# A change to a kernel

A Trainium2 kernel in Tile. Each change is traced through the code before it is run; then its result is given, and at the end why.

## The inputs

From the reference program:

~~~python
D_MODEL = 1024
BATCH = 1
SEQ = 512
DEPTH = 2
DEC_BATCH = 1
DEC_SEQ = 256
PAST_LEN = 128
GRID_W = 64
HEAD_DIM = 64
NA_HEADS = 8
NA_WIDTH = NA_HEADS * HEAD_DIM
NA_WIN_H_MAX = 8
NA_WIN_W = 16
GQA_Q_HEADS = 8
GQA_KV_HEADS = 2
GQA_Q_WIDTH = GQA_Q_HEADS * HEAD_DIM
GQA_KV_WIDTH = GQA_KV_HEADS * HEAD_DIM
ROPE_AXIS_DIM = HEAD_DIM // 2
ROPE_THETA = 10000.0
Q_BLOCK = 128
EPS = 1e-6
IN_SPLITS = (NA_WIDTH, NA_WIDTH, NA_WIDTH, NA_WIDTH,
             GQA_Q_WIDTH, GQA_KV_WIDTH, GQA_KV_WIDTH, GQA_Q_WIDTH,
             D_MODEL, D_MODEL)
D_IN = sum(IN_SPLITS)
kernel_name = "hybrid_natten_gqa_axial_encoder"
_drawn_inputs = setup_inputs
def setup_inputs(seed: int = 0) -> dict:
    key = jax.random.key(seed)
    ks = jax.random.split(key, 16)
    f32 = jnp.float32
    d = D_MODEL
    nrm = lambda k, shape: jax.random.normal(k, shape, dtype=f32)
    return {
        "x_prompt": nrm(ks[0], (BATCH, SEQ, d)),
        "x_sample": nrm(ks[1], (DEC_BATCH, DEC_SEQ, d)),
        "c_prompt": nrm(ks[2], (BATCH, d)),
        "c_sample": nrm(ks[3], (DEC_BATCH, d)),
        "norm_g": 1.0 + 0.02 * nrm(ks[4], (DEPTH, d)),
        "w_ada": nrm(ks[5], (DEPTH, d, 3 * d)) * (0.5 * d ** -0.5),
        "b_ada": 0.01 * nrm(ks[6], (DEPTH, 3 * d)),
        "w_in": nrm(ks[7], (DEPTH, d, D_IN)) * d ** -0.5,
        "b_gate": 0.01 * nrm(ks[8], (DEPTH, 2 * d)),
        "rpb": 0.02 * nrm(ks[9], (DEPTH, NA_HEADS, 2 * NA_WIN_H_MAX - 1, 2 * NA_WIN_W - 1)),
        "q_norm_g": 1.0 + 0.02 * nrm(ks[10], (DEPTH, HEAD_DIM)),
        "k_norm_g": 1.0 + 0.02 * nrm(ks[11], (DEPTH, HEAD_DIM)),
        "w_pa": nrm(ks[12], (DEPTH, NA_WIDTH, d)) * NA_WIDTH ** -0.5,
        "w_pb": nrm(ks[13], (DEPTH, GQA_Q_WIDTH, d)) * GQA_Q_WIDTH ** -0.5,
        "w_out": nrm(ks[14], (DEPTH, d, d)) * d ** -0.5,
        "final_g": 1.0 + 0.02 * nrm(ks[15], (d,)),
    }
def setup_inputs(seed=0):
    import zlib
    import numpy as np
    out = dict(_drawn_inputs(seed))
    spreads = {}
    factors = {'norm_g': 8.0,
     'b_ada': 8.0,
     'b_gate': 8.0,
     'rpb': 8.0,
     'q_norm_g': 8.0,
     'k_norm_g': 8.0,
     'final_g': 2.847}
    for name, (base, spread) in spreads.items():
        noise = np.random.default_rng([zlib.crc32(name.encode()), seed]).standard_normal(out[name].shape)
        drawn = base * np.exp(spread * noise) if base else spread * noise
        out[name] = __import__('jax').numpy.asarray(drawn.astype(out[name].dtype))
    for name, factor in factors.items():
        out[name] = (out[name] * factor).astype(out[name].dtype)
    return out
~~~

## The kernel

This version passes the check below. Parts that the changes do not touch are left out, as marked.

~~~python
from contextlib import ExitStack
import concourse.bass as bass
import concourse.tile as tile
from concourse import mybir
from concourse._compat import with_exitstack
F32 = mybir.dt.float32
F32R = mybir.dt.float32r
BF16 = mybir.dt.bfloat16
I32 = mybir.dt.int32
AF = mybir.ActivationFunctionType
ALU = mybir.AluOpType
AX = mybir.AxisListType
D = 1024
KC = 8
NP = 512
NS = 256
NT = NP + NS
DEPTH = 2
EPS = 1e-6
NGEN = 24
RPB_LEN = 1184
@with_exitstack
def trunk(ctx: ExitStack, tc: tile.TileContext, xT, wst, wad, vec, gain, trig, mask, eye, rpb, yT):
    nc = tc.nc
    A, V, G, T, S = nc.scalar, nc.vector, nc.gpsimd, nc.tensor, nc.sync
    const = ctx.enter_context(tc.tile_pool(name="const", bufs=1))
    hidp = ctx.enter_context(tc.tile_pool(name="hidp", bufs=1))
    wp = ctx.enter_context(tc.tile_pool(name="wp", bufs=2))
    vp = ctx.enter_context(tc.tile_pool(name="vp", bufs=2))
    genp = ctx.enter_context(tc.tile_pool(name="genp", bufs=1))
    ppool = ctx.enter_context(tc.tile_pool(name="ppool", bufs=4))
    ptp = ctx.enter_context(tc.tile_pool(name="ptp", bufs=2))
    up = ctx.enter_context(tc.tile_pool(name="up", bufs=1))
    bmp = ctx.enter_context(tc.tile_pool(name="bmp", bufs=2))
    smp = ctx.enter_context(tc.tile_pool(name="smp", bufs=6))
    drp = ctx.enter_context(tc.tile_pool(name="drp", bufs=1, space=bass.MemoryType.DRAM))
    ps_acc = ctx.enter_context(tc.tile_pool(name="ps_acc", bufs=3, space=bass.MemoryType.PSUM))
    ps_s = ctx.enter_context(tc.tile_pool(name="ps_s", bufs=2, space=bass.MemoryType.PSUM))
    ps_t = ctx.enter_context(tc.tile_pool(name="ps_t", bufs=2, space=bass.MemoryType.PSUM))
    ps_o = ctx.enter_context(tc.tile_pool(name="ps_o", bufs=1, space=bass.MemoryType.PSUM))
    ident = const.tile([128, 128], F32, name="ident")
    ones = const.tile([128, 128], F32, name="ones")
    masks = const.tile([128, 4, 256], BF16, name="masks")
    vecs = const.tile([128, 120], F32, name="vecs")
    cst = const.tile([128, 160], F32R, name="cst")
    csil = const.tile([128, 3, 16], F32, name="csil")
    ada_sc = const.tile([128, 8, 2], F32, name="ada_sc")
    ada_t = {}
    for l in range(DEPTH):
        for k in ("a", "shift", "gate"):
            ada_t[l, k] = const.tile([128, 8, 2], F32, name=f"ada_{k}{l}")
    bgh = const.tile([128, 32], F32, name="bgh")
    def v_c():
        return vecs[:, 0:16]
    def v_ng(l):
        return vecs[:, 16 + 8 * l:24 + 8 * l]
    def v_bada(l, s):
        o = 32 + 24 * l + 8 * s
        return vecs[:, o:o + 8]
    v_fg = vecs[:, 112:120]
    def pitch(ap):
        return ap.ap[0]
    def mm(out, lhsT, rhs, start, stop):
        T.matmul(out=out, lhsT=lhsT, rhs=rhs, start=start, stop=stop, skip_group_check=True)
    free = [f"g{i}" for i in range(NGEN)]
    owner = {}
    def galloc(shape, dtype, name):
        tag = free.pop(0)
        t = genp.tile(shape, dtype, tag=tag, name=name)
        owner[id(t)] = (tag, t)
        return t
    def gfree(t):
        tag, _ = owner.pop(id(t))
        free.append(tag)
# ... lines 75 to 81 left out
    srate = [0.5]
    def defer(k, fn):
        later.setdefault(step_no[0] + k, []).append(fn)
    def run_later():
        for fn in later.pop(step_no[0], []):
            fn()
    def slot_one():
        for fn in slots.pop(0):
            fn()
    def step(fn):
        fn()
        step_no[0] += 1
        run_later()
        if slots:
            credit[0] += rate[0]
            while credit[0] >= 1.0 and slots:
                credit[0] -= 1.0
                slot_one()
        else:
            credit[0] = 0.0
        if side:
            scredit[0] += srate[0]
            while scredit[0] >= 1.0 and side:
                scredit[0] -= 1.0
                side_one()
        else:
            scredit[0] = 0.0
    def side_one():
        for fn in side.pop(0):
            fn()
    def flush_later():
        while later:
            step_no[0] += 1
            run_later()
# ... lines 116 to 119 left out
    def w_load(upto):
        while loaded[0] < min(upto, n_half):
            i = loaded[0]
            r = wp.tile([128, 1024], F32, tag="raw", name="raw")
            S.dma_start(out=r, in_=wst[i])
            raws[i] = r
            loaded[0] += 1
# ... lines 127 to 129 left out
    def plan_chunk(name, nh):
        chunk_of[name] = (pos[0], nh)
        for k in range(nh):
            splits.append((name, k))
        pos[0] += nh
    done_split = [0]
    def split_one():
# ... lines 137 to 141 left out
        if k == 0:
            wts[name] = (
                wp.tile([128, 8, 256], F32R, tag="whi", name="whi"),
                wp.tile([128, 8, 256], F32R, tag="wlo", name="wlo"),
# ... lines 146 to 151 left out
        V.tensor_sub(out=lo[:, 4 * k:4 * k + 4, :], in0=rv, in1=h.bitcast(F32))
        done_split[0] += 1
        w_load(i + 3)
    def need_split(name):
        a, n = chunk_of[name]
        while done_split[0] < a + n:
            split_one()
    def ahead(name, at):
        a, n = chunk_of[name]
        nxt = a + n
        if done_split[0] <= nxt + 1 and done_split[0] >= nxt and nxt < len(splits):
            nm = splits[nxt][0]
            nn = chunk_of[nm][1]
            if done_split[0] < nxt + nn:
                split_one()
    hid = {}
    def make_hid(l, xs):
        rb = rms_bc(xs)
        pend = []
        for k in range(KC):
            x = xs[k]
            hi = hidp.tile([128, NT], F32R, tag=f"hh{k}", name=f"hh{k}")
            lo = hidp.tile([128, NT], F32R, tag=f"hl{k}", name=f"hl{k}")
# ... lines 175 to 186 left out
    def hid_lo(l, k, t1, hi, lo):
        for g, (o, n) in enumerate(((0, NP), (NP, NS))):
            V.scalar_tensor_tensor(
                out=lo[:, o:o + n], in0=t1[:, o:o + n], scalar=ada_t[l, "shift"][:, k, g:g + 1],
                in1=hi[:, o:o + n].bitcast(F32), op0=ALU.add, op1=ALU.subtract)
        gfree(t1)
    sq_state = {}
    def sumsq_add(k, x):
        if k == 0:
            a = galloc([128, NT], F32, "ssq")
            sq_state["a"] = a
            A.activation(out=a, in_=x, func=AF.Square)
        else:
            q = galloc([128, NT], F32, "sq")
            A.activation(out=q, in_=x, func=AF.Square)
            V.tensor_add(out=sq_state["a"], in0=sq_state["a"], in1=q)
            gfree(q)
    def newton(x, n):
        y = smp.tile([128, n], F32, tag=f"ny{n}", name="ny", bufs=1)
        a = smp.tile([128, n], F32, tag=f"na{n}", name="na", bufs=1)
        V.tensor_scalar(out=y.bitcast(I32), in0=x.bitcast(I32), scalar1=1, scalar2=None,
                        op0=ALU.logical_shift_right)
        V.tensor_scalar(out=y.bitcast(I32), in0=y.bitcast(I32), scalar1=-1, scalar2=0x5F3759DF,
                        op0=ALU.mult, op1=ALU.add)
        for _ in range(3):
            V.scalar_tensor_tensor(out=a, in0=y, scalar=-0.5, in1=y, op0=ALU.mult, op1=ALU.mult)
            V.tensor_mul(out=a, in0=a, in1=x)
            V.scalar_tensor_tensor(out=y, in0=a, scalar=1.5, in1=y, op0=ALU.add, op1=ALU.mult)
        return y
    fill = []
    def filler(n):
        for _ in range(n):
            if fill:
                for fn in fill.pop(0):
                    fn()
    def rms_bc(xs):
        acc = sq_state.pop("a")
        filler(3)
        ps = ps_t.tile([128, 6], F32, tag="t", name="ssps")
# ... lines 226 to 228 left out
        ms = smp.tile([128, 6], F32, tag="ms", name="ms")
        V.tensor_scalar(out=ms, in0=ps, scalar1=1.0 / D, scalar2=EPS, op0=ALU.mult, op1=ALU.add)
# ... lines 231 to 233 left out
        rb = [ps_s.tile([128, NP], F32, tag="s", name="rbp"), ps_s.tile([128, NS], F32, tag="s", name="rbs")]
        V.tensor_mul(out=dg, in0=ident.unsqueeze(1).to_broadcast([128, 6, 128]),
                     in1=r.unsqueeze(2).to_broadcast([128, 6, 128]))
# ... lines 237 to 246 left out
        dst = ada_t[l, key]
# ... lines 248 to 257 left out
        V.tensor_add(out=ada_sc, in0=src, in1=b)
# ... lines 259 to 263 left out
    def ada_rows(l, sec, i, acc, n):
        rows = smp.tile([4, 256], F32, tag="rows", name="rows", bufs=1)
        A.activation(out=rows[0:n, :], in_=acc[0:n, :], func=AF.Copy)
        return rows
    def ada_col(l, sec, i, rows, n):
        if i == 0:
            ada_cols[l, sec] = (const.tile([128, 8, 4], F32, tag="adacols", name="adacols", bufs=2), n)
        cols = ada_cols[l, sec][0]
        pt = ps_t.tile([128, 2, 4], F32, tag="t", name="adat")
        for m in range(2):
            T.transpose(pt[:, m, 0:n], rows[0:n, 128 * m:128 * m + 128], ident[0:n, 0:n])
        V.tensor_copy(out=cols[:, 2 * i:2 * i + 2, 0:n], in_=pt[:, :, 0:n])
        if i == 3:
            ada_fin(l, sec)
    def ada_slots(l, sec, split, alloc, free_, ahead_):
# ... lines 279 to 283 left out
        def load(k):
            raw[k] = alloc("raw", [128, 2, 256], F32)
            S.dma_start(out=raw[k], in_=wad[l, sec, k])
        def cut(k):
            h = alloc("hi", [128, 2, 256], F32R)
            lo = alloc("lo", [128, 2, 256], F32R)
            A.activation(out=h, in_=raw[k], func=AF.Copy)
            V.tensor_sub(out=lo, in0=raw[k], in1=h.bitcast(F32))
            free_(raw.pop(k))
            hl[k] = (h, lo)
        def mul(k):
            i, q = divmod(k, 4)
            if q == 0:
                cell[i] = ps_o.tile([128, 256], F32, tag="o", name="adap")
# ... lines 298 to 311 left out
        def rows_(i):
            cell[i, "r"] = ada_rows(l, sec, i, cell.pop(i), n)
        def col_(i):
            ada_col(l, sec, i, cell.pop((i, "r")), n)
# ... lines 316 to 324 left out
    def pool_alloc(kind, shape, dtype):
        if kind == "raw":
            return ppool.tile(shape, dtype, tag="p", name="adaraw")
        return ptp.tile(shape, dtype, tag="pth" if kind == "hi" else "ptl", name="adasplit")
    def gen_alloc(kind, shape, dtype):
        return galloc(shape, dtype, "ada" + kind)
    def token_chunk(name, evac, kouter=False):
        need_split(name)
        hi, lo = wts.pop(name)
        def mms(out, i, k, st):
            hh, hl = hid[k]
            sl = slice(128 * i, 128 * i + 128)
            mm(out, hh[:, sl], hi[:, k, :], st, False)
            mm(out, hh[:, sl], lo[:, k, :], False, False)
            mm(out, hl[:, sl], hi[:, k, :], False, k == KC - 1)
        if kouter:
            accs = [ps_acc.tile([128, 2, 256], F32, tag="acc", name="acct") for _ in range(3)]
            for k in range(KC):
                def f(k=k):
                    for i in range(6):
                        mms(accs[i // 2][:, i % 2, :], i, k, k == 0 and i % 2 == 0)
                    if k in (2, 4):
                        ahead(name, k)
                step(f)
            for b in range(3):
                evac(b, accs[b])
            return
        cur = {}
        for b in range(3):
            for j in range(4):
                def f(b=b, j=j):
                    if j == 0:
                        cur[b] = ps_acc.tile([128, 2, 256], F32, tag="acc", name="acct")
                    i = 2 * b + j // 2
                    for k in range(4 * (j % 2), 4 * (j % 2) + 4):
                        mms(cur[b][:, j // 2, :], i, k, k == 0 and j == 0)
                    if j == 3:
                        evac(b, cur[b])
                    if b == 0 and j == 2 or b == 1 and j == 1:
                        ahead(name, j)
                step(f)
    def feat_chunk(name, src, nk, evac, ksteps=2):
        need_split(name)
        hi, lo = wts.pop(name)
        cur = {}
        per = ksteps
        def mms(out, m, g, k, st):
            xh, xl = src[k]
            sl = slice(0, NP) if g == 0 else slice(NP, NT)
            ms = slice(128 * m, 128 * m + 128)
            mm(out, hi[:, k, ms], xh[:, sl], st, False)
            mm(out, hi[:, k, ms], xl[:, sl], False, False)
            mm(out, lo[:, k, ms], xh[:, sl], False, k == nk - 1)
        cnt = [0]
        for g in range(2):
            for m in range(2):
                kk = per * (1 + g)
                for k0 in range(0, nk, kk):
                    def f(g=g, m=m, k0=k0, kk=kk):
                        if k0 == 0:
                            if g == 0:
                                cur[m, 0] = ps_acc.tile([128, NP], F32, tag="acc", name="accp")
                            elif m == 0:
                                s_ = ps_acc.tile([128, 2, NS], F32, tag="acc", name="accs")
                                cur[0, 1] = s_[:, 0, :]
                                cur[1, 1] = s_[:, 1, :]
                        for k in range(k0, k0 + kk):
                            mms(cur[m, g], m, g, k, k == 0 and (g == 0 or m == 0))
                        if k0 + kk == nk:
                            if g == 0:
                                evac(m, 0, cur[m, 0])
                            elif m == 1:
                                evac(0, 1, cur[0, 1])
                                evac(1, 1, cur[1, 1])
                        cnt[0] += 1
                        if cnt[0] in (3, 6):
                            ahead(name, k0)
                    step(f)
    RNG = ((0, NP), (NP, NS))
    def evac_v(v4, b, acc):
        tiles = slice(2 * b, 2 * b + 2)
        vv = v4[:, tiles].rearrange("p t (r e) (u d) -> p (t r) (e u) d", e=2, u=2)
        base = v4[:, tiles]
        off = base.offset
        pp = pitch(base)
        hi_o = bass.AP(base.tensor, off, [pp, [256, 4], [192, 2], [1, 64]])
        lo_o = bass.AP(base.tensor, off + 64, [pp, [256, 4], [64, 2], [1, 64]])
        src = acc.rearrange("p t (r e d) -> p (t r) e d", e=2, d=64)
        A.activation(out=hi_o, in_=src, func=AF.Copy)
        V.tensor_sub(out=lo_o, in0=src, in1=hi_o.bitcast(F32))
    def evac_q(Q, hp, src, sl, fold=False, scale=0.125):
        p0 = 64 * hp
        p1 = 64 - p0
# ... lines 418 to 423 left out
        for s, a, b in pieces:
# ... lines 425 to 429 left out
            V.scalar_tensor_tensor(out=lo, in0=s, scalar=scale, in1=h.bitcast(F32), op0=ALU.mult, op1=ALU.subtract)
    def evac_k(Kh, Kl, hp, src, sl):
        p0 = 64 * hp
        p1 = 64 - p0
        h = Kh[p0:p0 + 64, sl]
        A.activation(out=h, in_=src[p0:p0 + 64], func=AF.Copy)
        A.activation(out=Kh[p1:p1 + 64, sl], in_=src[p0:p0 + 64], func=AF.Copy)
        V.tensor_sub(out=Kl[p0:p0 + 64, sl], in0=src[p0:p0 + 64], in1=h.bitcast(F32))
        V.tensor_sub(out=Kl[p1:p1 + 64, sl], in0=src[p0:p0 + 64], in1=h.bitcast(F32))
    def evac_o(dst, hp, op, o, n):
        p0 = 64 * hp
        p1 = 64 - p0
        tmp = smp.tile([128, NP], F32, tag="otmp", name="otmp", bufs=1)
        A.activation(out=tmp[p0:p0 + 64, 0:n], in_=op[p1:p1 + 64, 0:n], func=AF.Copy, scale=0.5)
        V.scalar_tensor_tensor(out=dst[p0:p0 + 64, o:o + n], in0=op[p0:p0 + 64, 0:n], scalar=0.5,
                               in1=tmp[p0:p0 + 64, 0:n], op0=ALU.mult, op1=ALU.add)
    def evac_pt(t):
        h = ptp.tile([128, 2, 256], F32R, tag="pth", name="pth")
        lo = ptp.tile([128, 2, 256], F32R, tag="ptl", name="ptl")
        A.activation(out=h, in_=t, func=AF.Copy)
        V.tensor_sub(out=lo, in0=t, in1=h.bitcast(F32))
        return h, lo
    def bm_build(l, h):
        U = up.tile([128, 1184], F32, tag="u", name="u")
# ... lines 454 to 456 left out
        bm = bmp.tile([128, 4, 256], F32, tag="bm", name="bm")
        pp = pitch(U)
        def pv(kc0, nk):
            return bass.AP(U.tensor, U.offset + 472 - 15 * kc0, [pp, [-15, nk], [-1, 8]])
        def sv(kk0, nk):
            return bass.AP(U.tensor, U.offset + 474 + 708 - 15 * kk0, [pp, [-15, nk], [-1, 4]])
        def add(o, mk, u, r):
            G.tensor_tensor(out=o.rearrange("p (c r) -> p c r", r=r), in0=u,
                            in1=mk.rearrange("p (c r) -> p c r", r=r), op=ALU.add)
# ... lines 466 to 473 left out
    def na_slots(l, h, base, Q, Kh, Kl, v4, dst, on_done, first):
        st = {}
        hp = h % 2
        hi4 = h % 4
        def at(k, fn):
            while len(slots_abs) <= base + k:
                slots_abs.append([])
            slots_abs[base + k].append(fn)
        def qk(i):
            if i >= 4:
                c = NP + 128 * (i - 4)
                return Q[:, c:c + 128], [K[:, NP:NT] for K in (Kh, Kl)]
            if i == 0:
                ks = [bass.AP(K.tensor, K.offset, [pitch(K), [384, 2], [1, 128]]) for K in (Kh, Kl)]
                return Q[:, 0:128], ks
            return Q[:, 128 * i:128 * i + 128], [K[:, 128 * (i - 1):128 * (i - 1) + 256] for K in (Kh, Kl)]
        def scores(u):
            sp = ps_s.tile([128, 2, 256], F32, tag="s", name="sp")
            for j in range(2):
                q, ks = qk(2 * u + j)
                mm(sp[:, j, :], q, ks[0], j == 0, False)
                mm(sp[:, j, :], q, ks[1], False, True)
            P = ppool.tile([128, 2, 256], F32, tag="p", name="p")
            ss = smp.tile([128, 8], F32, tag="ss", name="ss")
            bm = st["bm"]
            for j in range(2):
                bi = (1, 0, 0, 0, 2, 3)[2 * u + j]
                V.tensor_tensor_reduce(out=P[:, j, :], in0=sp[:, j, :], in1=bm[:, bi, :], scale=-1.0,
                                       scalar=3e38, op0=ALU.add, op1=ALU.min, accum_out=ss[:, j:j + 1])
            st["p", u] = (P, ss)
        def exps(u):
            P, ss = st["p", u]
            for j in range(2):
                A.activation(out=P[:, j, :], in_=P[:, j, :], func=AF.Exp, scale=-1.0,
                             bias=ss[:, j:j + 1], accum_out=ss[:, 2 + j:3 + j])
        def norm(u):
            P, ss = st["p", u]
            V.reciprocal(out=ss[:, 4:6], in_=ss[:, 2:4])
            for j in range(2):
                V.tensor_scalar(out=P[:, j, :], in0=P[:, j, :], scalar1=ss[:, 4 + j:5 + j], scalar2=None,
                                op0=ALU.mult)
        def p_of(i, b):
            return st["p", i // 2][0][:, i % 2, 128 * b:128 * b + 128]
        def trans(w):
            t = ps_t.tile([128, 2, 256], F32, tag="t", name="tp")
            if w == 2:
                for b in range(2):
                    for j in range(2):
                        T.transpose(t[:, b, 128 * j:128 * j + 128], p_of(4 + j, b), ident)
            else:
                for q in range(2):
                    blk = 2 * w + q
                    if blk in (0, 3):
                        src = p_of(0, 0 if blk == 0 else 1)
                        o = t[:, q, :]
                        T.transpose(bass.AP(o.tensor, o.offset, [pitch(o), [192, 2], [1, 64]]), src, ident)
                        T.transpose(t[:, q, 64:192], p_of(1 if blk == 0 else 3, 0 if blk == 0 else 1), ident)
                    else:
                        T.transpose(t[:, q, 0:128], p_of(blk, 1), ident)
                        T.transpose(t[:, q, 128:256], p_of(blk + 1, 0), ident)
            st["t", w] = t
        def ev(w):
            st["pt", w] = evac_pt(st.pop(("t", w)))
        def pv_p():
            o = ps_o.tile([128, NP], F32, tag="o", name="op")
            n = 0
            for blk in (0, 3, 1, 2):
                c = (0, 64, 192, 256)[blk]
                for pt in st["pt", blk // 2]:
                    mm(o[:, c:c + 256], v4[:, blk, hi4, :], pt[:, blk % 2, :], n == 0, n == 7)
                    n += 1
            st["o"] = o
        def pv_s():
            o = ps_o.tile([128, NP], F32, tag="o", name="os")
            n = 0
            for b in range(2):
                for pt in st["pt", 2]:
                    mm(o[:, 0:256], v4[:, 4 + b, hi4, :], pt[:, b, :], n == 0, n == 3)
                    n += 1
            st["o"] = o
        def pre():
            if first:
                st["bm"] = bm_build(l, h)
            else:
                st["bm"] = bms.pop((l, h))
            if h < 7:
                bms[l, h + 1] = bm_build(l, h + 1)
        at(0, pre)
        for u in range(3):
            at(u, lambda u=u: scores(u))
            at(u + 1, lambda u=u: exps(u))
            at(u + 2, lambda u=u: norm(u))
        at(4, lambda: trans(0))
        at(5, lambda: ev(0))
        at(5, lambda: trans(1))
        at(6, lambda: ev(1))
        at(7, pv_p)
        at(8, lambda: evac_o(dst, hp, st.pop("o"), 0, NP))
        at(8, lambda: trans(2))
        at(9, lambda: ev(2))
        at(10, pv_s)
        at(11, lambda: evac_o(dst, hp, st.pop("o"), NP, NS))
        at(3, on_done)
    def gqa_slots(base, h, Q, Kh, Kl, vg, dst, on_done):
        st = {}
        hp = h % 2
        vi = 2 * (h // 4) + hp
        def at(k, fn):
            while len(slots_abs) <= base + k:
                slots_abs.append([])
            slots_abs[base + k].append(fn)
        def scores(i):
            sp = ps_s.tile([128, 512], F32, tag="s", name="gsp")
            ss = smp.tile([128, 8], F32, tag="ss", name="gss")
            if i < 4:
                q = Q[:, 128 * i:128 * i + 128]
                mm(sp, q, Kh[:, 0:NP], True, False)
                mm(sp, q, Kl[:, 0:NP], False, True)
                V.tensor_reduce(out=ss[:, 0:1], in_=sp, axis=AX.X, op=ALU.max, negate=True)
            else:
                for j in range(2):
                    c = NP + 128 * j
                    mm(sp[:, 256 * j:256 * j + 256], Q[:, c:c + 128], Kh[:, NP:NT], j == 0, False)
                    mm(sp[:, 256 * j:256 * j + 256], Q[:, c:c + 128], Kl[:, NP:NT], False, True)
                V.tensor_reduce(out=ss[:, 0:2], in_=sp.rearrange("p (a b) -> p a b", a=2), axis=AX.X,
                                op=ALU.max, negate=True)
            st["s", i] = (sp, ss)
        def exps(i):
            sp, ss = st["s", i]
            P = ppool.tile([128, 512], F32, tag="p", name="gp")
            if i < 4:
                A.activation(out=P, in_=sp, func=AF.Exp, bias=ss[:, 0:1], accum_out=ss[:, 2:3])
            else:
                for j in range(2):
                    A.activation(out=P[:, 256 * j:256 * j + 256], in_=sp[:, 256 * j:256 * j + 256], func=AF.Exp,
                                 bias=ss[:, j:j + 1], accum_out=ss[:, 2 + j:3 + j])
            st["p", i] = P
        def norm(i):
            _, ss = st.pop(("s", i))
            P = st["p", i]
            n = 1 if i < 4 else 2
            w = 512 // n
            V.reciprocal(out=ss[:, 4:4 + n], in_=ss[:, 2:2 + n])
            for j in range(n):
                V.tensor_scalar(out=P[:, w * j:w * j + w], in0=P[:, w * j:w * j + w],
                                scalar1=ss[:, 4 + j:5 + j], scalar2=None, op0=ALU.mult)
        def trans(half, w):
            t = ps_t.tile([128, 2, 256], F32, tag="t", name="gtp")
            for q in range(2):
                for j in range(2):
                    if half < 2:
                        b = 2 * w + q
                        src = st["p", 2 * half + j][:, 128 * b:128 * b + 128]
                    else:
                        src = st["p", 4][:, 256 * j + 128 * q:256 * j + 128 * q + 128]
                    T.transpose(t[:, q, 128 * j:128 * j + 128], src, ident)
            st["t", half, w] = t
        def ev(half, w):
            st["pt", half, w] = evac_pt(st.pop(("t", half, w)))
        def pv(half):
            o = ps_o.tile([128, NP], F32, tag="o", name="go")
            nb = 4 if half < 2 else 2
            n = 0
            for b in range(nb):
                for pt in st["pt", half, b // 2]:
                    mm(o[:, 0:256], vg[:, (b if half < 2 else 4 + b), vi, :], pt[:, b % 2, :], n == 0, n == 2 * nb - 1)
                    n += 1
            st["o", half] = o
        def ov(half):
            evac_o(dst, hp, st.pop(("o", half)), 256 * half, 256)
        for i, k in enumerate((0, 1, 2, 3, 8)):
            at(k, lambda i=i: scores(i))
            at(k + 1, lambda i=i: exps(i))
            at(k + 2, lambda i=i: norm(i))
        at(4, lambda: trans(0, 0))
        at(5, lambda: ev(0, 0))
        at(5, lambda: trans(0, 1))
        at(6, lambda: ev(0, 1))
        at(7, lambda: pv(0))
        at(8, lambda: ov(0))
        at(8, lambda: trans(1, 0))
        at(9, lambda: ev(1, 0))
        at(9, lambda: trans(1, 1))
        at(10, lambda: ev(1, 1))
        at(11, lambda: pv(1))
        at(12, lambda: ov(1))
        at(12, lambda: trans(2, 0))
        at(13, lambda: ev(2, 0))
        at(14, lambda: pv(2))
        at(15, lambda: ov(2))
        at(9, on_done)
    bms = {}
    slots_abs = []
    def push_slots(upto=None):
        n = len(slots_abs) if upto is None else min(upto, len(slots_abs))
        while pushed[0] < n:
            slots.append(slots_abs[pushed[0]])
            pushed[0] += 1
# ... lines 672 to 688 left out
    def nxt(name):
        assert todo.pop(0) == name, name
    with tc.manual_schedule():
# ... lines 692 to 695 left out
        xs_tiles = [vp.tile([128, 4, NT], F32, tag="v", name="x0") for _ in range(2)]
# ... lines 697 to 700 left out
        V.scalar_tensor_tensor(out=u, in0=th, scalar=1.0, in1=v_c(), op0=ALU.add, op1=ALU.mult)
        V.tensor_scalar(out=cs, in0=u, scalar1=0.5, scalar2=None, op0=ALU.mult)
        c4 = cst[:, 0:32].rearrange("p (k f) -> p k f", f=4)
        csv = cs.rearrange("p (k g) -> p k g", g=2)
        V.tensor_copy(out=c4[:, :, 0:2], in_=csv)
        V.tensor_sub(out=c4[:, :, 2:4], in0=csv, in1=c4[:, :, 0:2].bitcast(F32))
        V.tensor_scalar(out=bgh, in0=vecs[:, 80:112], scalar1=0.5, scalar2=None, op0=ALU.mult)
# ... lines 708 to 726 left out
        for l in range(DEPTH):
# ... lines 728 to 733 left out
            def va(i, kouter):
                nxt(("va", l, i))
                cell = {}
                def evv(b, acc):
                    if not cell:
                        cell[0] = vp.tile([128, 6, 4, 128], F32R, tag="v", name="v4")
                    evac_v(cell[0], b, acc)
                token_chunk(("va", l, i), evv, kouter)
                v4s[i] = cell[0]
# ... lines 743 to 748 left out
            for p in range(4):
# ... lines 750 to 752 left out
                Kls = [galloc([128, NT], F32R, "Kl") for _ in range(2)]
                def evp(m, g, ps, Qs=Qs, Khs=Khs, Kls=Kls):
                    o, n = RNG[g]
                    for hp in range(2):
                        if m == 0:
                            evac_q(Qs[hp], hp, ps, slice(o, o + n), fold=g == 0)
                        else:
                            evac_k(Khs[hp], Kls[hp], hp, ps, slice(o, o + n))
                feat_chunk(("pair", l, p), hid, KC, evp)
                oa[p] = galloc([128, NT], F32, "oa")
                for hp in range(2):
                    h = 2 * p + hp
                    def dn(hp=hp, Qs=Qs, Khs=Khs, Kls=Kls):
                        gfree(Qs[hp])
                        gfree(Khs[hp])
                        gfree(Kls[hp])
                    na_slots(l, h, slot_base, Qs[hp], Khs[hp], Kls[hp], v4s[h // 4], oa[p], dn, h == 0)
                    slot_base += 8
                push_slots(slot_base)
            gn = galloc([128, 4, 64], F32, "gn")
            S.dma_start(out=gn, in_=gain[l].unsqueeze(0).to_broadcast([128, 4, 64]))
            tr = galloc([128, 6, 2, 64], F32, "tr")
# ... lines 775 to 784 left out
            GQ = [None] * 8
            GK = []
            def rope_evac(nh, tab, cell, b, acc):
                w = 64 * nh
                src = acc[:, :, 0:w].rearrange("p t (h d) -> p t h d", d=64)
                if not cell:
                    cell["r"] = [galloc([128, 3, 256], F32, "rr") for _ in range(2 if nh == 4 else 1)]
                    cell["ss"] = smp.tile([128, 6, nh], F32, tag=f"qss{nh}", name="qss", bufs=2)
# ... lines 793 to 826 left out
            def qb(i):
                nxt(("qb", l, i))
                cell = {}
                token_chunk(("qb", l, i), lambda b, acc: rope_evac(4, tabs[0], cell, b, acc))
                def fin():
                    cell["o"] = rope_finish(4, cell)
                def tr_(pr):
                    Qs = [galloc([128, NT], F32R, "GQ") for _ in range(2)]
                    o = cell["o"]
                    for g, (c, n) in enumerate(RNG):
                        t = ps_t.tile([128, n], F32, tag="t", name="qt")
                        for j in range(n // 128):
                            T.transpose(t[:, 128 * j:128 * j + 128], o[4 * g + j][:, 128 * pr:128 * pr + 128], ident)
                        for hp in range(2):
                            evac_q(Qs[hp], hp, t, slice(c, c + n))
                    for hp in range(2):
                        GQ[4 * i + 2 * pr + hp] = Qs[hp]
                    if pr == 1:
                        for t_ in cell["r"]:
                            gfree(t_)
                defer(2, fin)
                defer(4, lambda: tr_(0))
                defer(6, lambda: tr_(1))
            qb(0)
            qb(1)
            nxt(("kvb", l))
            cell = {}
            vg = vp.tile([128, 6, 4, 128], F32R, tag="v", name="vg")
            GK = []
            def kv_evac(b, acc):
                rope_evac(2, tabs[1], cell, b, acc)
                base = vg[:, 2 * b:2 * b + 2]
                pp = pitch(base)
                src = acc[:, :, 128:256].rearrange("p t (k d) -> p t k d", d=64)
                for e in range(2):
                    hi = bass.AP(base.tensor, base.offset + 192 * e, [pp, [512, 2], [256, 2], [1, 64]])
                    lo = bass.AP(base.tensor, base.offset + 64 + 64 * e, [pp, [512, 2], [256, 2], [1, 64]])
                    A.activation(out=hi, in_=src, func=AF.Copy)
                    V.tensor_sub(out=lo, in0=src, in1=hi.bitcast(F32))
            token_chunk(("kvb", l), kv_evac)
            def kfin():
                cell["o"] = rope_finish(2, cell)
            def ktr():
                o = cell["o"]
                GK.extend([[galloc([128, NT], F32R, "GK") for _ in range(2)] for _ in range(2)])
                for g, (c, n) in enumerate(RNG):
                    t = ps_t.tile([128, n], F32, tag="t", name="kt")
                    for j in range(n // 128):
                        T.transpose(t[:, 128 * j:128 * j + 128], o[4 * g + j], ident)
                    for hp in range(2):
                        evac_k(GK[hp][0], GK[hp][1], hp, t, slice(c, c + n))
                for t_ in cell["r"]:
                    gfree(t_)
                for t_ in tabs:
                    gfree(t_)
            defer(1, kfin)
            defer(2, ktr)
            push_slots()
            oaz = {}
            def zev(m, o, zt, chunk, ps, g):
                c, n = RNG[g]
                sl = slice(c, c + n)
                k = 2 * chunk + m
                src = o[k]
                if g == 0:
                    zt[m] = galloc([128, NT], F32, "zt")
                z = zt[m]
                A.activation(out=z[:, sl], in_=ps, func=AF.Tanh, scale=0.5)
                V.scalar_tensor_tensor(out=z[:, sl], in0=z[:, sl], scalar=1.0, in1=ps, op0=ALU.add, op1=ALU.mult)
                if g == 1:
                    def fin():
                        hi = galloc([128, NT], F32R, "zh")
                        lo = galloc([128, NT], F32R, "zl")
                        G.tensor_mul(out=z, in0=z, in1=src)
                        gfree(src)
                        o.pop(k)
                        A.activation(out=hi, in_=z, func=AF.Copy)
                        V.tensor_sub(out=lo, in0=z, in1=hi.bitcast(F32))
                        gfree(z)
                        oaz[k] = (hi, lo)
                    defer(1 + 2 * m, fin)
            def zchunk(kind, o, need):
                for i in range(2):
                    nxt((kind, l, i))
                    zt = {}
                    feat_chunk((kind, l, i), hid, KC, lambda m, g, ps: zev(m, o, zt, i, ps, g))
                flush_later()
            while slots and len(slots_abs) - pushed[0] + len(slots) > 0 and slots:
                slot_one()
            zchunk("za", oa, None)
# ... lines 917 to 922 left out
                    def alloc_ob(pr=pr):
                        ob[pr] = galloc([128, NT], F32, "ob")
# ... lines 925 to 927 left out
                def gdn(h=h):
                    gfree(GQ[h])
                    if h % 4 == 3:
                        gfree(GK[h // 4][0])
                        gfree(GK[h // 4][1])
                class Lazy:
                    def __init__(self, pr):
                        self.pr = pr
                    def __getitem__(self, ix):
                        return ob[self.pr][ix]
# ... lines 938 to 942 left out
            for br, (gk, pk) in enumerate((("ga", "pa"), ("gb", "pb"))):
                if br == 1:
# ... lines 945 to 949 left out
                    if l + 1 < DEPTH:
                        for s_ in (1, 0):
                            side.extend(ada_slots(l + 1, s_, True, pool_alloc, lambda t: None, 3))
                        srate[0] = len(side) / 100.0
                for i in range(4):
                    nxt((gk, l, i))
                    ths = {}
                    def gev(m, g, ps):
                        c, n = RNG[g]
                        bc = 16 * l + 8 * br + 2 * i + m
                        if g == 0:
                            ths[m] = galloc([128, NT], F32, "th")
                        A.activation(out=ths[m][:, c:c + n], in_=ps, func=AF.Tanh, scale=0.5,
                                     bias=bgh[:, bc:bc + 1])
                    feat_chunk((gk, l, i), hid, KC, gev)
                    nxt((pk, l, i))
                    def yev(m, g, ps):
                        c, n = RNG[g]
                        k = 2 * i + m
                        t = ths[m]
                        V.scalar_tensor_tensor(out=t[:, c:c + n], in0=t[:, c:c + n], scalar=1.0, in1=ps,
                                               op0=ALU.add, op1=ALU.mult)
                        if g == 1:
                            if br == 0:
                                mrg[k] = t
                            else:
                                def fin():
                                    a = mrg.pop(k)
                                    G.tensor_add(out=t, in0=t, in1=a)
                                    gfree(a)
                                    if k >= 6:
                                        hi = hidp.tile([128, NT], F32R, tag=f"hh{k}", name="mh")
                                        lo = hidp.tile([128, NT], F32R, tag=f"hl{k}", name="ml")
                                    else:
                                        hi = galloc([128, NT], F32R, "mh")
                                        lo = galloc([128, NT], F32R, "ml")
                                    A.activation(out=hi, in_=t, func=AF.Copy)
                                    V.tensor_sub(out=lo, in0=t, in1=hi.bitcast(F32))
                                    gfree(t)
                                    merged[k] = (hi, lo)
                                defer(1 + m, fin)
                    feat_chunk((pk, l, i), oaz, 4, yev)
                if br == 1:
                    flush_later()
                for hi, lo in oaz.values():
                    gfree(hi)
                    gfree(lo)
            xn_tiles = [vp.tile([128, 4, NT], F32, tag="v", name="xn") for _ in range(2)]
            xn = [xn_tiles[k // 4][:, k % 4, :] for k in range(KC)]
            xdn = drp.tile([D, NT], F32, name=f"xd{l}")
            xsrc = xT if l == 0 else xd
            res = {}
            def ld(k):
                if k < KC:
                    res[k] = galloc([128, NT], F32, "res")
                    S.dma_start(out=res[k], in_=xsrc[128 * k:128 * k + 128, :])
            ld(0)
            ld(1)
            for i in range(4):
                nxt(("wo", l, i))
                def wev(m, g, ps):
                    c, n = RNG[g]
                    k = 2 * i + m
                    V.scalar_tensor_tensor(out=xn[k][:, c:c + n], in0=ps, scalar=ada_t[l, "gate"][:, k, g:g + 1],
                                           in1=res[k][:, c:c + n], op0=ALU.mult, op1=ALU.add)
                    if g == 1:
                        gfree(res.pop(k))
                        sumsq_add(k, xn[k])
                        if l + 1 < DEPTH:
                            S.dma_start(out=xdn[128 * k:128 * k + 128, :], in_=xn[k])
                        ld(k + 2)
                feat_chunk(("wo", l, i), merged, KC, wev)
            for k, (hi, lo) in merged.items():
                if k < 6:
                    gfree(hi)
                    gfree(lo)
# ... lines 1026 to 1041 left out
def _layout(inputs):
# ... lines 1043 to 1046 left out
    def to_T(x, rows):
        cols = x.shape[0] // rows
        return x.reshape(rows, cols, D).transpose(1, 0, 2).reshape(rows * cols, D).T
# ... lines 1050 to 1054 left out
    def halves(w):
        k = w.shape[0] // 512
        return [w[512 * i:512 * i + 512].reshape(4, 128, 256).transpose(1, 0, 2).reshape(128, 1024) for i in range(k)]
    def hperm(w):
        n = w.shape[1] // 64
        return w.reshape(w.shape[0], n, 64)[:, :, perm].reshape(w.shape[0], n * 64)
    def cols(w, sl, i, n=256):
        return w[:, sl][:, n * i:n * i + n]
    st = []
# ... lines 1064 to 1086 left out
    def col(v):
        return v.reshape(-1, 128).T
# ... lines 1089 to 1105 left out
    NEG = -1e30
# ... lines 1107 to 1127 left out
_INS = ["xT", "wst", "wad", "vec", "gain", "trig", "mask", "eye", "rpb"]
def kernel(**inputs):
# ... lines 1130 to 1134 left out
    args = [
        nc.dram_tensor(f"in_{n}", arrays[n].shape, mybir.dt.from_np(arrays[n].dtype), kind="ExternalInput").ap()
        for n in _INS
    ]
    args.append(nc.dram_tensor("out_y", (D, NT), F32, kind="ExternalOutput").ap())
# ... lines 1140 to 1143 left out
    def back(t, rows):
        cols = t.shape[1] // rows
        return np.ascontiguousarray(t.T.reshape(cols, rows, D).transpose(1, 0, 2).reshape(1, rows * cols, D))
    return back(y[:, :NP], 8), back(y[:, NP:], 4)
~~~

## The check

Each version is built for the chip and then run in the instruction-level simulator with its race detector on. The run must end, and the outputs must be finite and agree with the reference within bounds. A version can fail by a data race, a semaphore race, a deadlock, NaN or inf, wrong values, a read of memory that it has not written, or a refusal by the build. The simulator fills memory that was never written with NaN and refuses most reads of bytes that still belong to an earlier tile. Tile gives a tile its slot at its first write; tiles of one tag take their slots in the order in which the code first writes them, while other ready work may be reordered; a deadlock over slots is found when the kernel is built.

## Change 1, to the kernel above

~~~diff
--- before.py
+++ after.py
@@ -343,11 +343,11 @@
                 def f(k=k):
                     for i in range(6):
                         mms(accs[i // 2][:, i % 2, :], i, k, k == 0 and i % 2 == 0)
+                        if k == KC - 1 and i % 2 == 1:
+                            evac(i // 2, accs[i // 2])
                     if k in (2, 4):
                         ahead(name, k)
                 step(f)
-            for b in range(3):
-                evac(b, accs[b])
             return
         cur = {}
         for b in range(3):
@@ -359,7 +359,7 @@
                     for k in range(4 * (j % 2), 4 * (j % 2) + 4):
                         mms(cur[b][:, j // 2, :], i, k, k == 0 and j == 0)
                     if j == 3:
-                        evac(b, cur[b])
+                        defer(2, lambda: evac(b, cur[b]))
                     if b == 0 and j == 2 or b == 1 and j == 1:
                         ahead(name, j)
                 step(f)
@@ -392,10 +392,10 @@
                             mms(cur[m, g], m, g, k, k == 0 and (g == 0 or m == 0))
                         if k0 + kk == nk:
                             if g == 0:
-                                evac(m, 0, cur[m, 0])
+                                defer(2, lambda: evac(m, 0, cur[m, 0]))
                             elif m == 1:
-                                evac(0, 1, cur[0, 1])
-                                evac(1, 1, cur[1, 1])
+                                defer(2, lambda: evac(0, 1, cur[0, 1]))
+                                defer(2, lambda: evac(1, 1, cur[1, 1]))
                         cnt[0] += 1
                         if cnt[0] in (3, 6):
                             ahead(name, k0)
@@ -493,6 +493,9 @@
                 q, ks = qk(2 * u + j)
                 mm(sp[:, j, :], q, ks[0], j == 0, False)
                 mm(sp[:, j, :], q, ks[1], False, True)
+            st["s", u] = sp
+        def bias_max(u):
+            sp = st.pop(("s", u))
             P = ppool.tile([128, 2, 256], F32, tag="p", name="p")
             ss = smp.tile([128, 8], F32, tag="ss", name="ss")
             bm = st["bm"]
@@ -561,19 +564,20 @@
         at(0, pre)
         for u in range(3):
             at(u, lambda u=u: scores(u))
-            at(u + 1, lambda u=u: exps(u))
-            at(u + 2, lambda u=u: norm(u))
-        at(4, lambda: trans(0))
-        at(5, lambda: ev(0))
-        at(5, lambda: trans(1))
-        at(6, lambda: ev(1))
-        at(7, pv_p)
-        at(8, lambda: evac_o(dst, hp, st.pop("o"), 0, NP))
-        at(8, lambda: trans(2))
-        at(9, lambda: ev(2))
-        at(10, pv_s)
-        at(11, lambda: evac_o(dst, hp, st.pop("o"), NP, NS))
+            at(u + 1, lambda u=u: bias_max(u))
+            at(u + 2, lambda u=u: exps(u))
+            at(u + 3, lambda u=u: norm(u))
         at(3, on_done)
+        at(6, lambda: trans(0))
+        at(7, lambda: ev(0))
+        at(7, lambda: trans(1))
+        at(8, lambda: ev(1))
+        at(9, pv_p)
+        at(9, lambda: trans(2))
+        at(10, lambda: evac_o(dst, hp, st.pop("o"), 0, NP))
+        at(10, lambda: ev(2))
+        at(12, pv_s)
+        at(13, lambda: evac_o(dst, hp, st.pop("o"), NP, NS))
     def gqa_slots(base, h, Q, Kh, Kl, vg, dst, on_done):
         st = {}
         hp = h % 2
@@ -584,17 +588,22 @@
             slots_abs[base + k].append(fn)
         def scores(i):
             sp = ps_s.tile([128, 512], F32, tag="s", name="gsp")
-            ss = smp.tile([128, 8], F32, tag="ss", name="gss")
             if i < 4:
                 q = Q[:, 128 * i:128 * i + 128]
                 mm(sp, q, Kh[:, 0:NP], True, False)
                 mm(sp, q, Kl[:, 0:NP], False, True)
-                V.tensor_reduce(out=ss[:, 0:1], in_=sp, axis=AX.X, op=ALU.max, negate=True)
             else:
                 for j in range(2):
                     c = NP + 128 * j
                     mm(sp[:, 256 * j:256 * j + 256], Q[:, c:c + 128], Kh[:, NP:NT], j == 0, False)
                     mm(sp[:, 256 * j:256 * j + 256], Q[:, c:c + 128], Kl[:, NP:NT], False, True)
+            st["s", i] = sp
+        def rowmax(i):
+            sp = st["s", i]
+            ss = smp.tile([128, 8], F32, tag="ss", name="gss")
+            if i < 4:
+                V.tensor_reduce(out=ss[:, 0:1], in_=sp, axis=AX.X, op=ALU.max, negate=True)
+            else:
                 V.tensor_reduce(out=ss[:, 0:2], in_=sp.rearrange("p (a b) -> p a b", a=2), axis=AX.X,
                                 op=ALU.max, negate=True)
             st["s", i] = (sp, ss)
@@ -643,25 +652,26 @@
             evac_o(dst, hp, st.pop(("o", half)), 256 * half, 256)
         for i, k in enumerate((0, 1, 2, 3, 8)):
             at(k, lambda i=i: scores(i))
-            at(k + 1, lambda i=i: exps(i))
-            at(k + 2, lambda i=i: norm(i))
-        at(4, lambda: trans(0, 0))
-        at(5, lambda: ev(0, 0))
-        at(5, lambda: trans(0, 1))
-        at(6, lambda: ev(0, 1))
-        at(7, lambda: pv(0))
-        at(8, lambda: ov(0))
-        at(8, lambda: trans(1, 0))
-        at(9, lambda: ev(1, 0))
-        at(9, lambda: trans(1, 1))
-        at(10, lambda: ev(1, 1))
-        at(11, lambda: pv(1))
-        at(12, lambda: ov(1))
-        at(12, lambda: trans(2, 0))
-        at(13, lambda: ev(2, 0))
-        at(14, lambda: pv(2))
-        at(15, lambda: ov(2))
-        at(9, on_done)
+            at(k + 1, lambda i=i: rowmax(i))
+            at(k + 2, lambda i=i: exps(i))
+            at(k + 3, lambda i=i: norm(i))
+        at(10, on_done)
+        at(6, lambda: trans(0, 0))
+        at(7, lambda: ev(0, 0))
+        at(7, lambda: trans(0, 1))
+        at(8, lambda: ev(0, 1))
+        at(9, lambda: pv(0))
+        at(10, lambda: ov(0))
+        at(9, lambda: trans(1, 0))
+        at(10, lambda: ev(1, 0))
+        at(10, lambda: trans(1, 1))
+        at(11, lambda: ev(1, 1))
+        at(13, lambda: pv(1))
+        at(14, lambda: ov(1))
+        at(13, lambda: trans(2, 0))
+        at(14, lambda: ev(2, 0))
+        at(16, lambda: pv(2))
+        at(17, lambda: ov(2))
     bms = {}
     slots_abs = []
     def push_slots(upto=None):
@@ -768,7 +778,9 @@
                         gfree(Kls[hp])
                     na_slots(l, h, slot_base, Qs[hp], Khs[hp], Kls[hp], v4s[h // 4], oa[p], dn, h == 0)
                     slot_base += 8
-                push_slots(slot_base)
+                defer(3, lambda n=slot_base: push_slots(n))
+            flush_later()
+            push_slots()
             gn = galloc([128, 4, 64], F32, "gn")
             S.dma_start(out=gn, in_=gain[l].unsqueeze(0).to_broadcast([128, 4, 64]))
             tr = galloc([128, 6, 2, 64], F32, "tr")
@@ -844,9 +856,9 @@
                     if pr == 1:
                         for t_ in cell["r"]:
                             gfree(t_)
-                defer(2, fin)
-                defer(4, lambda: tr_(0))
-                defer(6, lambda: tr_(1))
+                defer(3, fin)
+                defer(5, lambda: tr_(0))
+                defer(7, lambda: tr_(1))
             qb(0)
             qb(1)
             nxt(("kvb", l))
@@ -879,9 +891,8 @@
                     gfree(t_)
                 for t_ in tabs:
                     gfree(t_)
-            defer(1, kfin)
-            defer(2, ktr)
-            push_slots()
+            defer(3, kfin)
+            defer(4, ktr)
             oaz = {}
             def zev(m, o, zt, chunk, ps, g):
                 c, n = RNG[g]
@@ -909,8 +920,7 @@
                 for i in range(2):
                     nxt((kind, l, i))
                     zt = {}
-                    feat_chunk((kind, l, i), hid, KC, lambda m, g, ps: zev(m, o, zt, i, ps, g))
-                flush_later()
+                    feat_chunk((kind, l, i), hid, KC, lambda m, g, ps, zt=zt, i=i: zev(m, o, zt, i, ps, g))
             while slots and len(slots_abs) - pushed[0] + len(slots) > 0 and slots:
                 slot_one()
             zchunk("za", oa, None)
@@ -954,7 +964,7 @@
                 for i in range(4):
                     nxt((gk, l, i))
                     ths = {}
-                    def gev(m, g, ps):
+                    def gev(m, g, ps, i=i, ths=ths):
                         c, n = RNG[g]
                         bc = 16 * l + 8 * br + 2 * i + m
                         if g == 0:
@@ -963,7 +973,7 @@
                                      bias=bgh[:, bc:bc + 1])
                     feat_chunk((gk, l, i), hid, KC, gev)
                     nxt((pk, l, i))
-                    def yev(m, g, ps):
+                    def yev(m, g, ps, i=i, ths=ths):
                         c, n = RNG[g]
                         k = 2 * i + m
                         t = ths[m]
@@ -989,8 +999,7 @@
                                     merged[k] = (hi, lo)
                                 defer(1 + m, fin)
                     feat_chunk((pk, l, i), oaz, 4, yev)
-                if br == 1:
-                    flush_later()
+                flush_later()
                 for hi, lo in oaz.values():
                     gfree(hi)
                     gfree(lo)
@@ -1007,7 +1016,7 @@
             ld(1)
             for i in range(4):
                 nxt(("wo", l, i))
-                def wev(m, g, ps):
+                def wev(m, g, ps, i=i):
                     c, n = RNG[g]
                     k = 2 * i + m
                     V.scalar_tensor_tensor(out=xn[k][:, c:c + n], in0=ps, scalar=ada_t[l, "gate"][:, k, g:g + 1],
@@ -1019,6 +1028,7 @@
                             S.dma_start(out=xdn[128 * k:128 * k + 128, :], in_=xn[k])
                         ld(k + 2)
                 feat_chunk(("wo", l, i), merged, KC, wev)
+            flush_later()
             for k, (hi, lo) in merged.items():
                 if k < 6:
                     gfree(hi)
~~~

### Trace

**1. Inventory.**
- `token_chunk` kouter: evac moves inside the k=7 step, right after the odd `i` of each `acc` bank.
- `token_chunk` plain and `feat_chunk`: evacs go through `defer(2, ...)`, so `acc` banks (bufs=3) live longer.
- `na_slots`: `scores` splits into `scores` and `bias_max`, and later stages shift. Tags `s`, `p`, `ss`, `t`, `pth`/`ptl` and `o` are touched.
- `gqa_slots`: `rowmax` is split out, later stages shift, and `on_done` goes from 9 to 10.
- Pair loop: `push_slots` is deferred by 3, with a flush and a full push after it.
- `qb`/`kvb`: fin and transposes are deferred further, and a `push_slots()` goes.
- `zchunk`: default arguments are added and its flush is removed.
- `gev`, `yev`, `wev`: default arguments are added; a flush comes after both branches and after `wo`.

**2. What does `defer(2)` mean?** `f` runs with `step_no = s`, so the key is s+2. `step` raises it to s+1, and the callback runs after the next step's `fn`. An evac is therefore emitted one whole step late. Lambdas inside `f(b=b, j=j)` or `f(g=g, m=m, ...)` read locals of that call, and `cur` belongs to the chunk. No late binding arises there.

**3. Do three `acc` banks suffice?** In a token chunk, b=0 ends at step 4, b=1 allocates at step 5, and evac 0 follows step 5: two live. In a feature chunk with nk=8, m=0 ends at step 4 and m=1 opens at step 5. The shared g=1 tile opens at step 9 while m=1's evac is pending: two live. For nk=4, opens fall at steps 1, 3 and 5 and evacs follow steps 3, 5 and 7: two live. The kouter chunk takes all three. Before layer 1's `make_hid`, `flush_later()` after `wo` empties the queue.

**4. kouter evac.** At k=7, i=1, both halves of `accs[0]` have had their last `mm` (`k == KC - 1`), and later matmuls write `accs[1]` and `accs[2]`, other banks. `cell[0]` exists when `v4s[i] = cell[0]` runs. In a plain chunk the first evac comes after step 5 of 12, so `cell[0]` exists there too.

**5. Can a deferred evac see changed outer names?**
- `evp` has defaults.
- `gev` and `yev` also read `br`. The last `pa` evac (key s+2) is run by the new `flush_later()` before `br` becomes 1, so `mrg[k] = t` takes the right branch.
- `ths` is one dict per i. `gev` g=1 runs at s+2 and the first `yev` at s+4, so the tanh is written first.
- `kv_evac` and `ktr` read the outer `cell`, which the printed lines do not rebind before they run; `va` and `qb` use their own.
- `wev` reads `xn`, `res` and `xdn`, which stay put until the flush.

**6. Are Q and K written before the scores?** The g=1 `evp` has key s+2. `defer(3, lambda n=slot_base: push_slots(n))` is called at s+1, hence key s+4. The write is emitted first. For p=3 the flush runs keys in ascending order.

**7. `na_slots` by hand.** Slot 0: scores0. Slot 1: bias_max0, scores1. Slot 2: exps0, bias_max1, scores2. Slot 3: norm0, exps1, bias_max2, `on_done`. Slot 5: norm2. Q and K are last read in slot 2, before their `gfree`. Tag `s` has two live at most. P tiles start in slots 1, 2, 3; P0 and P1 end with trans(1) in slot 7, P2 with trans(2) in slot 9. The next head's first P comes in slot 9, after it in list order: four bufs hold. `pth` pairs arise in 7 and 8, are read in 9, then ev(2) in 10 and pv_s in 12. `o` runs 9-10 and 12-13, and the next head starts at 17. `st["o"]` is popped before it is set again.

**8. `gqa_slots` by hand, one head.** Slot 2 holds exps0, rowmax1, scores2 in that order, so `s` stays at two. exps read `(sp, ss)` that `rowmax` stored one slot before. norm4 is in 11 and trans(2,0) in 13. `pth`: 7, 8, read in 9; 10, 11, read in 13; 14, read in 16. `o`: 9-10, 13-14, 16-17.

**9. Two GQA heads overlapping.** The spacing is on lines left out. Suppose 8. P4 starts in 10, the next P0..P3 in 10, 11, 12, 13, and trans(2,0) in 13 comes before P3: four. In 17, `ov(2)` precedes the next `pv(0)`. In 16, `pv(2)` precedes the next ev(0,1). Tag `s` is the exception: scores4 and the next scores0 sit in 8, the next scores1 in 9, and exps4 only in 10. Does that cycle? The third bank waits for exps4 on ScalarE. exps4 needs rowmax4 (slot 9, VectorE) and a P buffer freed by trans(0,1) in slot 7; neither is behind that matmul on TensorE. The engines are independent streams, so the wait costs time and does not close a ring if order is kept per engine. With spacing 9, exps4 comes first anyway. What remains open is whether the builder demands the release earlier in emission order.

**10. The 24 `genp` tags.** An empty `free` would stop the build.
- After `ktr` (key s+5, before the first zt at s+6): oa 4, GQ 8, GK 4 = 16. `za` peaks at 18 + 2 + 2 = 22 and ends at 20.
- The pending `za` fins fall at s+3 and s+5, the first `th` at s+6, so no stacking occurs.
- In `ga`/`pa`, th adds 2 per i while GQ leaves two per pair. A pace of about one slot per step peaks near 23; the actual pace is left out.
- In `gb`/`pb`, before the last i: mrg 2, merged 12, oaz 8 = 22, and two `th` make exactly 24. The i=2 fins run at s+3 and s+4, before the next th at s+6, and k>=6 takes `hidp`. It fits.
- In the pair loop, the later push may keep pair p's Q/K a few steps longer. A rough 20 to 22 at `qb` stays under 24, though the rate is not printed.

**11. Rope order.** The last `rope_evac` has key s+2, `fin` and `kfin` s+4, `ktr` s+5. If unseen lines of `rope_evac` defer by one, s+3 still precedes. Those lines are left out and cannot be settled. `qb(1)` takes its `rr` at s+6 and `tr_(1)` frees the old ones at s+8; the old order had the same overlap. `vg` is first written inside `kvb` and takes the first v4's slot, whose last readers are heads 0 to 3.

**12. Slots and drains.** The removed `push_slots()` is replaced by the one after the pair flush, when all NA slots are in `slots_abs`. The `while slots` loop before `zchunk("za", ...)` still drains any that are left, so `oa` is complete. `feat_chunk(pa)` and `feat_chunk(pb)` read `oaz` 12 steps after the last z chunk, beyond its fins. `merged` is complete after the flush. `res[k+2]` is loaded when k's g=1 evac frees its tile, before the next chunk's evac.

**13. Weighing.** No printed line gives a certain fault. The riskiest new access is the third `s` bank at a GQA head overlap, closed by exps4 depending only on earlier TensorE work. Next is the exact 24 of `genp`, closed by the fins at s+3 and s+4. The forecast is a pass, with slot deadlock as the main alternative.

Verdict before the run: it passes the check (chance of passing: 66 in 100).

### Result

The version passed the check.

## Why change 1 passed

A near version read memory that it had not written, or went out of bounds:

~~~text
RuntimeError: Attempt to read data for sbuf tensor oa_1964 (id: 278) accessed memory that's potentially conflicting with
  - Q_876 (line 69, id: 145)
~~~

From that version to this one:

~~~diff
--- before.py
+++ after.py
@@ -781,4 +781,5 @@
                 defer(3, lambda n=slot_base: push_slots(n))
             flush_later()
+            push_slots()
             gn = galloc([128, 4, 64], F32, "gn")
             S.dma_start(out=gn, in_=gain[l].unsqueeze(0).to_broadcast([128, 4, 64]))
~~~

The easiest place to break was the tail of the last natten head. Counted from the layer's base, head 7 starts at slot 56, and its latest entry `at(13, ...)` makes slot 69. The deferred `push_slots(n)` has n = 64 for the last pair, so it hands over slots 0 to 63 only. Slots 64 to 69 hold head 7's `ev(1)`, `pv_p`, `trans(2)`, `ev(2)`, `pv_s` and both `evac_o` calls, the only writers of partitions 64 to 127 of `oa[3]`. The change removes the old unbounded push after the `kvb` defers. The new `push_slots()` after `flush_later()` takes its place, so those slots are drained before `zchunk("za", oa, None)`.

The near version differs by that one line. Its `while slots` loop sees only what was pushed, so `za` runs with half of `oa[3]` unwritten. The message fits: a read of `oa_1964` meets bytes of `Q_876`, an earlier tile of the same `genp` tag. The reader is likely `G.tensor_mul(out=z, in0=z, in1=src)`; the message does not name the instruction. The rule that decides it, that most reads of bytes still belonging to an earlier tile are refused, comes from the check, and the refusal of this one from the message; the slot count comes from the code. The pass settles nothing about the chip.

The trace in hindsight. The forecast was right. Step 12 decided it: it names the push after the pair flush as the replacement and ties it to the drain and to a complete `oa`. It did not count the tail (64 slots pushed by the bounded calls, 70 filled), and step 13 ranked a third `s` bank and the 24 `genp` tags above it. Step 9 assumed a head spacing of 8, which is left out; steps 10 and 11 partly guessed, at the slot pace, the 20 to 22 estimate and `rope_evac`. The pass settles that neither the `s` tag nor `genp` blocked the build, but not which spacing is used.

To carry over. When a deferred queue is filled by bounded pushes and an unbounded push is moved or removed, count the entries that the last producer leaves beyond the bound, and check that they are pushed and drained before the first reader of its output.
